# A change to a kernel

A Trainium2 kernel in raw Bass. Each change is traced through the code before it is run; then its result is given, and at the end why.

## The inputs

From the reference program:

~~~python
D_MODEL = 1024
BATCH = 1
SEQ = 256
DEPTH = 2
CHUNK = 64
N_META = 16
N_PAD = CHUNK - N_META
N_MIXERS = 2
RMS_EPS = 1e-6
L2_EPS = 1e-6
GDN_QK_HEADS = 8
GDN_V_HEADS = 16
GDN_HEAD_DIM = 128
GDN_CONV = 4
GDN_KEY_DIM = GDN_QK_HEADS * GDN_HEAD_DIM
GDN_VAL_DIM = GDN_V_HEADS * GDN_HEAD_DIM
GDN_QKV_DIM = 2 * GDN_KEY_DIM + GDN_VAL_DIM
GDN_IN = GDN_QKV_DIM + GDN_VAL_DIM + 2 * GDN_V_HEADS
ML_HEADS = 4
ML_QK_DIM = 128
ML_V_DIM = 256
ML_GATE_CAP = 15.0
ML_QK_TOT = ML_HEADS * ML_QK_DIM
ML_V_TOT = ML_HEADS * ML_V_DIM
ML_IN = 2 * ML_QK_TOT + 2 * ML_V_TOT + 2 * ML_HEADS
FFN_DIM = 2816
FFN_CONV = 3
N_GDN_LAYERS = (DEPTH + 1) // 2
N_ML_LAYERS = DEPTH // 2
CONV_WIDTH = 512
CONV_K = 3
SWA_HEADS = 8
SWA_KV_HEADS = 2
SWA_HEAD_DIM = 64
WINDOW = 128
SWA_BLOCK = 128
GLA_HEADS = 4
GLA_DK = 64
GLA_DV = 128
GLA_GATE_RANK = 16
GLA_GATE_TAU = 16.0
GLA_CHUNK = 64
MLA_HEADS = 4
MLA_Q_RANK = 256
MLA_KV_RANK = 128
MLA_NOPE = 64
MLA_ROPE = 32
MLA_V = 128
MLA_BLOCK = 128
def setup_inputs(seed=0):
    out = dict(first_inputs(seed))
    for name, value in second_inputs(seed + 1).items():
        if name != "x":
            out[name + "_2"] = value
    return out
def setup_inputs(seed=0):
    import zlib
    import numpy as np
    out = dict(_drawn_inputs(seed))
    spreads = {}
    factors = {'ev_sinks_2': 8.0,
     'od_gla_w_gate_2': 3.784,
     'od_gla_b_gate_2': 8.0,
     'od_gla_norm_g_2': 8.0,
     'od_mla_q_norm_g_2': 8.0,
     'od_mla_kv_norm_g_2': 8.0}
    for name, (base, spread) in spreads.items():
        noise = np.random.default_rng([zlib.crc32(name.encode()), seed]).standard_normal(out[name].shape)
        drawn = base * np.exp(spread * noise) if base else spread * noise
        out[name] = __import__('jax').numpy.asarray(drawn.astype(out[name].dtype))
    for name, factor in factors.items():
        out[name] = (out[name] * factor).astype(out[name].dtype)
    return out
~~~

## The kernel

This version passes the check below. Parts that the changes do not touch are left out, as marked.

~~~python
from contextlib import ExitStack
import numpy as np
import concourse.bass as bass
from concourse import mybir
from concourse.alu_op_type import AluOpType as ALU
F32 = mybir.dt.float32
F32R = mybir.dt.float32r
ACT = mybir.ActivationFunctionType
AX = mybir.AxisListType.X
P = 128
D = 1024
KC = D // P
N_META, SEQ = 16, 256
T1 = N_META + SEQ
T2 = SEQ
# ... lines 16 to 23 left out
GROWS = 48
# ... lines 25 to 36 left out
WORK = 6720
SLOTS = 4
AHEAD = 3
BLOCK = 8 * P
# ... lines 41 to 46 left out
    def mark(self, name):
        self.seen += 1
        base, turns = self.loop or (0, 1)
        self.table[name] = (base, self.seen, turns)
        return self.sem, 1
    def repeat(self, turns):
        return _Repeat(self, turns)
    def at(self, name, i=None):
        if not self.counted and name not in self.table:
            return self.sem, 1
        base, seen, turns = self.table[name]
        per_turn = self.table.get(("per turn", base), 0)
        if i is None:
            return self.sem, base + (turns - 1) * per_turn + seen
        return self.sem, i * per_turn + (base + seen)
class _Repeat:
# ... lines 63 to 69 left out
    def __exit__(self, *_):
        s = self.steps
        s.table[("per turn", self.base)] = s.seen
# ... lines 73 to 79 stand in the diff
]
AT, _n = {}, 0
for _name, _cols in PARAMS:
    AT[_name] = (_n, _n + _cols)
    _n += _cols
NPARAM = _n
NFIRST = AT["gdn_gates"][1]
CONSTS = [
    ("ident", 128), ("ones", 128), ("upto", 128), ("neg_chunk", P), ("levels", len(LEVELS) * P), ("level0_t", P),
# ... lines 89 to 95 left out
NCONST = _n
# ... lines 97 to 104 left out
NBLOCKS = _n
COUNT = {n: c for n, _, c in PHASES}
def constants():
    c = np.zeros((P, NCONST), np.float32)
    r, q = np.arange(P)[:, None], np.arange(P)[None]
    put = lambda name, a: c[:a.shape[0], CAT[name][0]:CAT[name][0] + a.shape[1]].__setitem__(slice(None), a)
# ... lines 111 to 124 left out
    put("parity", (r // HEAD_T % 2 == np.arange(2)[None]).astype(np.float32))
    put("strip", np.broadcast_to(np.isin(np.arange(63), (15, 47)), (P, 63)).astype(np.float32))
    put("pick", np.where(np.isin(r[:GROWS] - np.arange(16)[None], (0, 32)), 1.0, 0.0).astype(np.float32))
    cols = np.arange(GROWS)[None]
    put("qsum", np.where((cols % 32 < GV) & (cols % 32 // 2 == r[:GK]), GD * GD * RMS_EPS, 0.0).astype(np.float32))
    put("swa_mask", np.concatenate([np.where(q > r, 0, NEG).astype(np.float32), same], 1))
    put("mla_mask", np.concatenate([0 * same, same], 1))
    freq = 10000.0 ** (-np.arange(0, 32, 2, dtype=np.float32) / 32)
# ... lines 133 to 140 stand in the diff
def tile_blocks(w):
    n = w.shape[1] // P
    return w.reshape(KC, P, n, P).transpose(2, 1, 0, 3).reshape(n, P, BLOCK)
def wide_blocks(w):
    return w.reshape(-1, P, BLOCK)
SWAP = np.r_[16:32, 0:16]
def lay_out(a):
    f = FF
    stream = []
# ... lines 150 to 153 left out
        both = np.stack([gate.reshape(D, FC, P), up.reshape(D, FC, P)], 2).reshape(D, 2 * f)
# ... lines 155 to 159 left out
    both = np.stack([values.reshape(D, 4, P), inputs.reshape(D, 4, P)], 2).reshape(D, 1024)
# ... lines 161 to 180 left out
    stream = np.concatenate(stream, 0)
    assert stream.shape == (NBLOCKS, P, BLOCK)
    params = np.zeros((P, NPARAM), np.float32)
    def put(name, v):
        params[:v.shape[0], AT[name][0]:AT[name][1]] = v
    def per_tile(v):
        return v.reshape(v.shape[0], -1, P).transpose(2, 1, 0).reshape(P, -1)
    def rows(v):
        return v.reshape(-1, P).T
    put("norm_w", rows(a["norm_w"].reshape(8, D)))
    put("gdn_conv", per_tile(a["gdn_conv_w"][0]))
    put("gdn_norm", a["gdn_norm_w"][0][:, None])
    put("ml_norm", rows(a["ml_norm_w"]))
    for n in range(2):
        cw = np.concatenate([a["ffn_conv_w"][n], a["ffn_conv_b"][n][None]], 0)
# ... lines 196 to 202 stand in the diff
    for name in ("ln_mix", "ln_ffn"):
        put(name, rows(np.stack([a[name + "_g_2"], a[name + "_b_2"]], 1).reshape(4, D)))
    put("sinks", np.broadcast_to(a["ev_sinks_2"], (P, 8)))
    zero = np.zeros(GV, np.float32)
    put("gdn_a_log", np.concatenate([a["gdn_a_log"][0], zero, a["gdn_a_log"][0]])[:, None])
    put("gdn_dt", np.concatenate([a["gdn_dt_bias"][0], zero, a["gdn_dt_bias"][0]])[:, None])
    put("gdn_sign", np.concatenate([zero + 1, zero - 1, zero + 1])[:, None])
    put("ml_ib", a["ml_gate_b"][0, :4][:, None])
# ... lines 211 to 228 stand in the diff
    def sb(name, shape):
        return ctx.enter_context(nc.sbuf_tensor(name, shape, F32))
# ... lines 231 to 253 left out
    big, hf = shared("big", [P, 48, T1], "hf", [P, 48, T1])
    mix, mixr = shared("mix", [P, KC, T1], "mixr", [P, KC, T1])
    cv = sb("cv", [P, 8, T1])
    work = sb("work", [P, WORK])
    bank = [ctx.enter_context(nc.psum_tensor(f"bank{i}", [P, 512], F32)) for i in range(8)]
    def pv(name, k=0, n=1, rows=P):
        lo = AT[name][0] + k
        return par[0:rows, lo:lo + n]
    def cn(name, rows=P, lo=0, cols=None):
        a, b = CAT[name]
        return con[0:rows, a + lo:a + lo + cols if cols else b]
    ones, ident = cn("ones"), cn("ident")
# ... lines 266 to 283 left out
    def S(phase, engine):
        key = f"{phase}_{engine}"
        if key not in steps:
            steps[key] = Steps(sem(key), table, key)
        return steps[key]
    def sp_stream(sp):
# ... lines 290 to 292 left out
        sp.dma_start(par[:, 0:NFIRST], params[:, 0:NFIRST]).then_inc(first_loaded, 16)
        for s in range(SLOTS):
            if s == AHEAD:
                sp.dma_start(par[:, NFIRST:NPARAM], params[:, NFIRST:NPARAM]).then_inc(loaded, 16)
                sp.dma_start(con[:, :], consts).then_inc(con_loaded, 16)
            sp.dma_start(raw[:, s, :], stream[s]).then_inc(block_loaded[s], 16)
        rounds = NBLOCKS // SLOTS
        r0, r1 = PLAIN.start // SLOTS, -(-PLAIN.stop // SLOTS)
        for s in range(SLOTS):
# ... lines 302 to 305 left out
            sp.dma_start(raw[:, s, :], stream[SLOTS + s]).then_inc(block_loaded[s], 16)
        with sp.Fori(0, r0 - 1) as r:
            for s in range(SLOTS):
                sp.wait_ge(block_split, r * SLOTS + splits(SLOTS + s))
                sp.dma_start(raw[:, s, :], stream[r * SLOTS + (2 * SLOTS + s)]).then_inc(block_loaded[s], 16)
        for n in range(r0 * SLOTS, r1 * SLOTS):
# ... lines 312 to 315 left out
            sp.dma_start(raw[:, n % SLOTS, :], stream[n + SLOTS]).then_inc(block_loaded[n % SLOTS], 16)
        with sp.Fori(0, rounds - 1 - r1) as r:
            for s in range(SLOTS):
                sp.wait_ge(block_split, r * SLOTS + splits(r1 * SLOTS + s))
                sp.dma_start(raw[:, s, :], stream[r * SLOTS + ((r1 + 1) * SLOTS + s)]).then_inc(block_loaded[s], 16)
        for n in range(rounds * SLOTS, NBLOCKS):
            sp.wait_ge(block_split, splits(n - SLOTS))
            sp.dma_start(raw[:, n % SLOTS, :], stream[n]).then_inc(block_loaded[n % SLOTS], 16)
# ... lines 324 to 339 left out
    def split_all(engine, split, phase, lo=0, count=None):
# ... lines 341 to 356 left out
        mm = nc.tensor.matmul
# ... lines 358 to 378 left out
        def tile(j, i=0, between=None):
            g = g0 + j
            pe.wait_ge(block_split, i * 8 + splits(b0 + j))
            pe.wait_ge(bank_free, i * 8 + (g + 1))
            C = asked(j) if phase == "ml_in" else T
            for k in range(KC):
                if between and k == 6:
                    between(pe)
                last = three(bank[g % 8][:, C], (b0 + j) % SLOTS, k, xs[:, k, C], xs[:, KC + k, C], k == 0, k == KC - 1)
            last.then_inc(block_used, 1)
# ... lines 389 to 425 left out
        def rows(k, i=None, ms=range(8), done=True):
            at = k if i is None else i * 8 + k
            lo = n + k if i is None else i * 8 + (n + k)
            pe.wait_ge(block_split, (0 if i is None else i * 8) + splits(b0 + k))
            ready(pe, k, i)
            for m in ms:
                if k == 0 and i is None:
                    pe.wait_ge(bank_free, g0 + m + 1)
                    bank_ready(pe, (g0 + m) % 8)
                last = three(rhs_out(g0 + m, phase), (b0 + k) % SLOTS, m, hf[:, half[at] if i is None else at, T], hf[:, half[lo] if i is None else lo, T], k == 0, k == n - 1)
                if i is None and k == n - 1 and m < 7:
                    last.then_inc(*S("wide", "pe").mark(f"{phase}_m{m}"))
            if done:
                last.then_inc(block_used, 1)
# ... lines 440 to 466 left out
        nc.scalar.activation(dst, dst, ACT.Exp, scale=-0.5).then_inc(*S("norm", "act").mark(f"{name}_scale"))
    def first_pe(pe, name, g):
        own, w = head_v[:, 0:P], pv("gdn_gates", 0, KC * GROWS).rearrange("p (k n) -> p k n", k=KC)
        pe.wait_ge(*S("init", "pool").at("ones"))
# ... lines 471 to 494 left out
    def first_act(act, name, g):
# ... lines 496 to 499 left out
        for m in range(UNSCALED_ACT):
            nc.scalar.activation(mix[:, m, :], hs[:, m, :], ACT.Copy, scale=pv("norm_w", m)).then_inc(*S("norm", "act").mark(f"{name}_p{m}"))
# ... lines 502 to 505 left out
    def first_dve(dve, name, row):
# ... lines 507 to 510 left out
        for m in range(UNSCALED_ACT, KC):
            nc.vector.tensor_scalar(mix[:, m, :], hs[:, m, :], pv("norm_w", row * KC + m), None, ALU.mult).then_inc(*S("norm", "dve").mark(f"{name}_p{m}"))
# ... lines 513 to 567 left out
    def post_act(act, name, g, phase):
# ... lines 569 to 574 left out
        nc.scalar.activation(rs[:, 1, lo:T1], bank[g % 8][:, lo:T1], ACT.Ln, bias=eps_1, scale=1.0 / D).then_inc(*S("norm", "act").mark(f"{name}_ln"))
        act.wait_ge(*S("norm", "act").at(f"{name}_ln"))
        nc.scalar.activation(rs[:, 1, lo:T1], rs[:, 1, lo:T1], ACT.Exp, scale=-0.5).then_inc(*S("norm", "act").mark(f"{name}_scale"))
    def post_dve(dve, name, g, row, split):
        v, lo = S("norm", "dve"), POST_FIRST[name]
        def scaled(m):
            dve.wait_ge(*S("norm", "act").at(f"{name}_{m}"))
            nc.vector.tensor_scalar(y[:, m, lo:T1], bank[(g - 8 + m) % 8][:, lo:T1], pv("norm_w", row * KC + m), None, ALU.mult).then_inc(bank_free, 1)
        scaled(0)
        for m in range(1, FIRST_SUM):
# ... lines 585 to 587 left out
            nc.vector.tensor_tensor(sq[:, 0, lo:T1], sq[:, 0, lo:T1], sq[:, m, lo:T1], ALU.add).then_inc(*v.mark(f"{name}_sum{m}"))
# ... lines 589 to 593 left out
    def add_y(dve, name, m):
# ... lines 595 to 604 left out
        nc.vector.tensor_tensor(hs[:, m, t], hs[:, m, t], y[:, m, t], ALU.add).then_inc(*v.mark(f"{name}_h{m}"))
    def pair_sum(dve, name, m, T, lo=0):
        v = S("norm", "dve")
        dve.wait_ge(*S("norm", "act").at(f"{name}_{m}"))
        nc.vector.tensor_tensor(sq[:, m, lo:T], sq[:, m - 1, lo:T], sq[:, m, lo:T], ALU.add).then_inc(*v.mark(f"{name}_pair{m}"))
    def four_sum(dve, name, m, T, lo=0):
        v = S("norm", "dve")
        if m % 4 == 3:
            dve.wait_ge(*v.at(f"{name}_pair{m}"))
            nc.vector.tensor_tensor(sq[:, m, lo:T], sq[:, m - 2, lo:T], sq[:, m, lo:T], ALU.add).then_inc(*v.mark(f"{name}_four{m}"))
# ... lines 615 to 645 left out
    def next_act(act, post, name, row, g, phase):
        t = slice(PRE_FIRST[name], T1)
        split_hi(act, fourth(phase))
        for m in range(KC):
            act.wait_ge(*S("norm", "dve").at(f"{post}_h{m}"))
            nc.scalar.activation(xs[:, m, t], hs[:, m, t], ACT.Copy, scale=pv("norm_w", row * KC + m)).then_inc(*S("norm", "act").mark(f"{name}_hi{m}"))
# ... lines 652 to 765 left out
    def ffn_dve(dve, f, g0):
        st, a_, b0 = S("ffn", "dve"), S("ffn", "act"), FIRST_BLOCK[f"up{f}"]
        T = T1 if f < 2 else T2
        dve.wait_ge(*S("norm", "act").at(f"pre{2 * f + 1}_scale" if f < 2 else f"ln{2 * f - 4}v_scale"))
        def pair(j, i, base):
# ... lines 771 to 786 left out
            else:
# ... lines 788 to 793 left out
                nc.vector.scalar_tensor_tensor(cv[:, t % 8 + 1, 0:T2], tiles[1][0][:, 0:T2], w_bias[:, 2 * j + 1:2 * j + 2], cv[:, t % 8, 0:T2],
                                               ALU.add, ALU.mult).then_inc(bank_free, 2)
# ... lines 796 to 833 left out
    at = lambda ap, c: ap[:, CHUNKS[c][0]:CHUNKS[c][0] + CHUNKS[c][1]]
# ... lines 835 to 889 left out
    def gdn_gates_act(act):
        g, a_ = G["gdn_g"], S("gdn", "act")
        A = nc.scalar.activation
        rows = lambda name: pv(name, rows=GROWS)
        act.wait_ge(bank_free, 8 + g + 1)
        A(row_x, row_t, ACT.Identity, bias=rows("gdn_dt"), scale=rows("gdn_sign")).then_inc(*a_.mark("gate_x"))
# ... lines 896 to 899 left out
        A(row_t, row_t, ACT.Exp, scale=-1.0).then_inc(*a_.mark("e"))
        act.wait_ge(*a_.at("e"))
        A(row_t, row_t, ACT.Ln, bias=1.0).then_inc(*a_.mark("softplus"))
        A(identr[:, :], ident, ACT.Copy).then_inc(*a_.mark("identr"))
# ... lines 904 to 907 left out
        v, a_ = S("gdn", "dve"), S("gdn", "act")
# ... lines 909 to 913 left out
        pl, c0 = S("gdn", "pool"), CONV0["gdn_in"]
# ... lines 915 to 979 left out
        m, v, a_, pl = S("gdn", "pe"), S("gdn", "dve"), S("gdn", "act"), S("gdn", "pool")
        mm, tr = nc.tensor.matmul, nc.tensor.transpose
# ... lines 982 to 1287 left out
        v, a_ = S("gdn", "dve"), S("gdn", "act")
# ... lines 1289 to 1297 left out
        v, a_ = S("gdn", "dve"), S("gdn", "act")
# ... lines 1299 to 1301 left out
        m, v, a_, pl = S("gdn", "pe"), S("gdn", "dve"), S("gdn", "act"), S("gdn", "pool")
        A = nc.scalar.activation
# ... lines 1304 to 1310 left out
        A(rk_row, rk_row, ACT.Exp, scale=-0.5).then_inc(*a_.mark("rk"))
# ... lines 1312 to 1475 left out
        m, v, a_, pl = S("gdn", "pe"), S("gdn", "dve"), S("gdn", "act"), S("gdn", "pool")
        tt, ts, stt = nc.vector.tensor_tensor, nc.vector.tensor_scalar, nc.vector.scalar_tensor_tensor
# ... lines 1478 to 1633 left out
        m, v, a_, pl = S("gdn", "pe"), S("gdn", "dve"), S("gdn", "act"), S("gdn", "pool")
        tt = nc.gpsimd.tensor_tensor
# ... lines 1636 to 1698 left out
    def ml_gates_act(act, split):
        g, s, v = G["ml_in"], S("ml", "act"), S("ml", "dve")
        A = nc.scalar.activation
# ... lines 1702 to 1707 left out
        A(f_row, f_row, ACT.Identity, bias=pv("ml_fb", rows=MH)).then_inc(*s.mark("fb"))
        A(i_row, i_row, ACT.Identity, bias=pv("ml_ib", rows=MH)).then_inc(*s.mark("ib"))
        act.wait_ge(*s.at("fb"))
        A(f_row, f_row, ACT.Tanh, scale=1.0 / GATE_CAP).then_inc(*s.mark("tf"))
        act.wait_ge(*s.at("ib"))
        A(i_row, i_row, ACT.Tanh, scale=1.0 / GATE_CAP).then_inc(*s.mark("i"))
# ... lines 1714 to 1718 left out
        A(s_row, s_row, ACT.Exp, scale=-GATE_CAP).then_inc(*s.mark("ef"))
        act.wait_ge(*s.at("ef"))
        A(s_row, s_row, ACT.Ln, bias=1.0).then_inc(*s.mark("lf"))
# ... lines 1722 to 1730 left out
    def ml_gates_dve(dve):
        s, a_ = S("ml", "dve"), S("ml", "act")
        ts, stt, tt = nc.vector.tensor_scalar, nc.vector.scalar_tensor_tensor, nc.vector.tensor_tensor
# ... lines 1734 to 1747 left out
        nc.vector.tensor_tensor_scan(bsum_row, f_row, f_row, 0.0, ALU.add, ALU.min).then_inc(*s.mark("bsum"))
# ... lines 1749 to 1756 left out
        tt(m_row, cmax_row, bsum_row, ALU.add).then_inc(*s.mark("m"))
# ... lines 1758 to 1760 left out
        a_ = S("ml", "act")
# ... lines 1762 to 1792 left out
    def ml_weights_pe(pe, h):
        m, v, a_ = S("ml", "pe"), S("ml", "dve"), S("ml", "act")
# ... lines 1795 to 1798 left out
        nc.tensor.matmul(ML_B[:, Q0:T1], sel, work[:, 6 * T1 + Q0:7 * T1], start=True, stop=True).then_inc(*m.mark(f"rows{h}"))
# ... lines 1800 to 1804 left out
        m, v, a_ = S("ml", "pe"), S("ml", "dve"), S("ml", "act")
# ... lines 1806 to 1818 left out
        m, v, a_, pl = S("ml", "pe"), S("ml", "dve"), S("ml", "act"), S("ml", "pool")
# ... lines 1820 to 1831 left out
        m, a_ = S("ml", "pe"), S("ml", "act")
# ... lines 1833 to 1863 left out
        m, v, a_ = S("ml", "pe"), S("ml", "dve"), S("ml", "act")
        A = nc.scalar.activation
# ... lines 1866 to 1922 left out
    def ml_dve(dve):
        m, v, a_ = S("ml", "pe"), S("ml", "dve"), S("ml", "act")
        ts, stt, tt = nc.vector.tensor_scalar, nc.vector.scalar_tensor_tensor, nc.vector.tensor_tensor
# ... lines 1926 to 1943 left out
        def total(h):
# ... lines 1945 to 1948 left out
            stt(rden, d_sq, RMS_EPS * MV, ML_F[:, Q0:T1], ALU.mult, ALU.add).then_inc(*v.mark(f"t{h}"))
        def scaled(h):
            dve.wait_ge(*a_.at(f"rs{h}"))
            for d in range(2):
                stt(mix[:, 2 * h + d, Q0:T1], (ML_D, ML_E)[d][:, Q0:T1], pv("ml_norm", 2 * h + d), rden, ALU.mult, ALU.mult).then_inc(*v.mark(f"w{h}{d}"))
# ... lines 1954 to 1995 left out
    def ml_pool(pool):
        v, pl = S("ml", "dve"), S("ml", "pool")
        nc.gpsimd.memset(work[:, 5 * T1:7 * T1], 0.0).then_inc(*pl.mark("clear_rows"))
# ... lines 1999 to 2001 left out
        for h in range(MH):
            pool.wait_ge(*v.at(f"P{h}"))
            for b, (lo, n) in enumerate(JB):
                d = QLO[b] - lo
                o = pbuf[h % 2][0:n, OFF[b]:OFF[b] + n - d]
                nc.gpsimd.tensor_tensor(o, o, cn("upto")[0:n, d:n], ALU.mult).then_inc(*pl.mark(f"P{h}" if b == 2 else f"P{h}{b}"))
# ... lines 2008 to 2020 left out
        name, g, a_ = f"ln{n}", G[f"lm{n}"], S("norm", "act")
# ... lines 2022 to 2037 left out
    def ln_dve(dve, n, which, layer, phase, wide, split):
        name, g = f"ln{n}", G[f"lm{n}"]
        st, a_ = S("norm", "dve"), S("norm", "act")
# ... lines 2041 to 2043 left out
        for m in range(KC):
            wide_done(dve, wide, m)
            stt(yt(m), X(m), ALPHA, bank[(g - 8 + m) % 8][:, 0:T2], ALU.mult, ALU.add).then_inc(*st.mark(f"{name}_y{m}"))
            if 1 <= m < YSUM:
# ... lines 2048 to 2050 left out
                nc.vector.tensor_tensor(total, yt(0) if m == 1 else total, yt(m), ALU.add).then_inc(*st.mark(f"{name}_ysum{m}"))
# ... lines 2052 to 2065 left out
        for m in range(KC):
            stt(yt(m), bank[g % 8][:, 0:T2], -1.0 / D, yt(m), ALU.mult, ALU.add).then_inc(*st.mark(f"{name}_c{m}"))
# ... lines 2068 to 2098 left out
    def residual_act(act, n, which, layer):
        for m in range(KC):
            act.wait_ge(*S("norm", "dve").at(f"ln{n}_g{m}"))
            nc.scalar.activation(X(m), yt(m), ACT.Identity, bias=pv(which, (2 * layer + 1) * KC + m)).then_inc(*S("norm", "act").mark(f"ln{n}_x{m}"))
# ... lines 2103 to 2113 left out
    OD_C, OD_X = [_o(n) for n in (6, 7, 0, 1, 2, 3)], [_o(4), _o(5)]
# ... lines 2115 to 2126 left out
        bk, wb, a_ = od_bank(t), w_bias[:, t % 8:t % 8 + 1], S("od", "act")
        scale = OD_SCALE[OD_TILES[t]]
# ... lines 2129 to 2136 left out
    def od_copied(engine, t):
        engine.wait_ge(*((bank_free, 8 + G["od_in"] + t + 1) if t < OD_FIRST else S("od", "act").at(f"tile{t}")))
# ... lines 2139 to 2149 left out
    qrot = [work[0:96, 4160 + h * T2:4160 + (h + 1) * T2] for h in range(4)]
# ... lines 2151 to 2154 left out
    krr, tmp96 = work[0:96, 6208:6464], work[0:96, 6464:6720]
# ... lines 2156 to 2237 left out
        v, m, a_ = S("swa", "dve"), S("swa", "pe"), S("swa", "act")
        A = nc.scalar.activation
        b0 = FIRST_BLOCK["ev_in"]
        def tile(j):
            split_hi(act, b0 + j + TAIL)
            if j < 14 and j % 2 == 0:
                act.wait_ge(block_used, b0 + j + 1)
                A(cv[:, (j - 6) // 2, 0:T2], bank[4][:, 0:T2], ACT.Copy).then_inc(*S("ev", "act").mark(f"tile{j}"))
# ... lines 2246 to 2290 left out
    def even_dve(dve):
        v, m, a_, e = S("swa", "dve"), S("swa", "pe"), S("swa", "act"), S("ev", "dve")
        ts, stt, tt = nc.vector.tensor_scalar, nc.vector.scalar_tensor_tensor, nc.vector.tensor_tensor
# ... lines 2294 to 2300 left out
        def tile(j):
            if j < 14:
                split_lo(dve, b0 + j + TAIL)
            if 7 < j < 14 and j % 2:
                product(j)
            if j >= 14:
                dve.wait_ge(block_used, b0 + j + 1)
                dve.wait_ge(*v.at(f"z{j - 14}_2"))
                tt(mix[:, 4 + j - 14, 0:T2], cv[:, 4 + j - 14, 0:T2], bank[4 + j % 2][:, 0:T2], ALU.mult).then_inc(*e.mark(f"tile{j}"))
                split_lo(dve, b0 + j + TAIL)
        def taps(t):
# ... lines 2312 to 2315 left out
            for tap in (1, 2):
                dve.wait_ge(*v.at(f"z{t}_{tap - 1}"))
                stt(o[:, tap:], z[:, 0:T2 - tap], w[tap], o[:, tap:], ALU.mult, ALU.add).then_inc(*v.mark(f"z{t}_{tap}"))
        def masked(j):
# ... lines 2320 to 2327 left out
            for b in range(2):
                stt(pr[:, b * per:(b + 1) * per, :], bank[SCORE_BANKS[j][b]][:, :].rearrange("p (u w) -> p u w", u=per), 64 ** -0.5, mk,
                    ALU.mult, ALU.add).then_inc(*v.mark(f"s{j}_{b}"))
# ... lines 2331 to 2337 left out
        def weights(j):
# ... lines 2339 to 2343 left out
            tt(sm, sm, es, ALU.add).then_inc(*v.mark(f"sd{j}"))
# ... lines 2345 to 2380 left out
                tile(14 + t)
            low(4 + t)
# ... lines 2383 to 2389 stand in the diff
    QG = spare[:, 1024:1536].rearrange("p (t i) -> p t i", t=2)
    RR = spare[:, 1536:1568].rearrange("p (t g) -> p t g", t=2)
    KG = [y[:, 2 * s:2 * s + 2, 0:T2] for s in range(PH)]
    latent = big[:, 12:17, :].rearrange("p a b -> p (a b)")
    KP, QP = ([latent[:, 256 * (2 * s + o):256 * (2 * s + o) + 256].rearrange("p (t i) -> p t i", t=2) for s in range(2)] for o in range(2))
    gp = [last_tiles[:, h * 512:512 + h * 512] for h in range(4)]
# ... lines 2396 to 2402 stand in the diff
        mm = nc.tensor.matmul
        for part in parts:
            if part == 0:
                pe.wait_ge(*S("gla", "dve").at("qg"))
                pe.wait_ge(*S("gla", "act").at("vt1"))
                pe.wait_ge(*S("mla", "act").at("t1_1"))
            pe.wait_ge(*S("gla", "pool").at(f"k{part}"))
# ... lines 2410 to 2424 left out
            last.then_inc(*S("gla", "pe").mark(f"s{part}"))
    def gla_keys_act(act, parts):
        A, v, a_ = nc.scalar.activation, S("gla", "dve"), S("gla", "act")
# ... lines 2428 to 2438 left out
        v, tt = S("gla", "dve"), nc.vector.tensor_tensor
# ... lines 2440 to 2456 left out
                           ).then_inc(*v.mark(f"k{part}" if t and half else f"k{part}{t}{half}"))
    def gla_gate_pe(pe):
# ... lines 2459 to 2469 stand in the diff
        pe.wait_ge(*S("gla", "dve").at("la"))
        for t in range(2):
            o, w = OD_C[0][:, t * 256:(t + 1) * 256], slice(t * 128, (t + 1) * 128)
            mm(o[:, 0:128], LA[:, 0, w], upto, start=True, stop=True)
            mm(o[:, 128:256], LA[:, 0, w], ones, start=True, stop=False)
            last = mm(o[:, 128:256], LA[:, 1, w], upto, start=False, stop=True)
        last.then_inc(*S("gla", "pe").mark("b"))
    def gla_values_pe(pe):
        m = S("gla", "pe")
        od_copied(pe, OD_AT[7])
        pe.wait_ge(*S("mla", "act").at("v1"))
# ... lines 2481 to 2484 left out
    def gla_outputs_pe(pe):
        mm, m, v, a_ = nc.tensor.matmul, S("gla", "pe"), S("gla", "dve"), S("gla", "act")
        pe.wait_ge(*S("mla", "act").at("out1"))
# ... lines 2488 to 2492 left out
        for h in range(4):
            pe.wait_ge(*a_.at(f"sq{h}"))
            mm(GB[h][:, 0:T2], ones, gs[h], start=True, stop=True).then_inc(*m.mark(f"ss{h}"))
# ... lines 2496 to 2504 stand in the diff
        tile(7)
        mla_values_pe(pe)
# ... lines 2507 to 2523 left out
    def od_banks_read(pe, b):
        if bank[b] in OD_X:
            pe.wait_ge(*S("od", "act").at(f"tile{14 + OD_X.index(bank[b])}"))
        elif bank[b] in OD_C[0:2]:
            pe.wait_ge(*S("gla", "dve").at("y3"))
        else:
            pe.wait_ge(*S("gla", "act").at("l3"))
    def odd_act(act):
        m, a_, d, dp = S("gla", "pe"), S("gla", "act"), S("mla", "act"), S("mla", "pe")
        A = nc.scalar.activation
# ... lines 2534 to 2541 left out
        def exps(n):
            W = 128 * (n + 1)
            act.wait_ge(*S("mla", "dve").at(f"e{n}"))
# ... lines 2545 to 2547 left out
        def out_(n):
            act.wait_ge(*dp.at(f"o{n}"))
            A(mix[:, 0:4, n * 128:(n + 1) * 128], OD_C[1 - n][:, :].rearrange("p (t i) -> p t i", t=4), ACT.Copy
# ... lines 2551 to 2559 stand in the diff
        tile(2)
        squared(1)
# ... lines 2562 to 2567 stand in the diff
        act.wait_ge(*a_.at("abs"))
        A(LB, LB, ACT.Exp, scale=-1.0).then_inc(*a_.mark("e"))
# ... lines 2570 to 2576 stand in the diff
        A(decay_sum, g, ACT.Copy).then_inc(*a_.mark("b"))
        act.wait_ge(*dp.at("k"))
        for h in range(4):
            A(krot[h][0:64], MK[h], ACT.Copy).then_inc(*d.mark(f"k{h}"))
# ... lines 2581 to 2583 left out
        for j in range(2):
            A(vmla[:, j, :], OD_C[2 + j][:, :], ACT.Copy).then_inc(*d.mark(f"v{j}"))
# ... lines 2586 to 2596 left out
        def values():
            out_(1)
            act.wait_ge(*m.at("vt"))
            for j in range(2):
                A(vg[:, j, :], OD_C[2 + j][:, :], ACT.Copy).then_inc(*a_.mark(f"vt{j}"))
# ... lines 2602 to 2625 left out
        for h in range(4):
            act.wait_ge(*S("gla", "dve").at(f"o{h}"))
            high(4 + h)
    def odd_dve(dve):
        m, v, a_, pl = S("gla", "pe"), S("gla", "dve"), S("gla", "act"), S("gla", "pool")
        ts, stt, tt = nc.vector.tensor_scalar, nc.vector.scalar_tensor_tensor, nc.vector.tensor_tensor
        tile = lambda t: od_tile_dve(dve, t)
        keys = lambda *parts: gla_keys_dve(dve, parts)
        def masks():
            dve.wait_ge(*m.at(f"s{PARTS[-1]}"))
            dve.wait_ge(*pl.at("gp"))
            for h in range(4):
                for lo in (0, 64):
                    both = lambda ap: ap[lo:lo + 64].rearrange("p (b q) -> p b q", q=256)[:, :, lo:128]
                    mask = cn("upto")[lo:lo + 64, lo:128].unsqueeze(1).to_broadcast([64, 2, 128 - lo])
                    tt(both(gp[h]), both(GB[h][:, :]), mask, ALU.mult).then_inc(*v.mark(f"p{lo}{h}"))
                nc.vector.tensor_copy(gp[h][:, 128:256], GB[h][:, 128:256]).then_inc(*v.mark(f"p{h}"))
        def low(k):
            dve.wait_ge(*S("norm", "act").at(f"od_hi{k}"))
# ... lines 2645 to 2651 stand in the diff
        dve.wait_ge(*a_.at("abs"))
        ts(LA, OD_C[0].rearrange("p (b c) -> p b c", b=2), 0.0, 1.0 / 16, ALU.min, ALU.mult).then_inc(*v.mark("min"))
        dve.wait_ge(*v.at("min"))
# ... lines 2655 to 2661 stand in the diff
        groups = lambda ap: ap.rearrange("p t (g k) -> p t g k", k=GR)
        nc.vector.memset(RR[:, :, 0:1], 0.0).then_inc(*v.mark("r0"))
        nc.vector.tensor_copy(RR[:, :, 1:NG], groups(decay_sum)[:, :, 0:NG - 1, GR - 1]).then_inc(*v.mark("r"))
# ... lines 2665 to 2696 left out
        for h in range(4):
            dve.wait_ge(*v.at(f"y{h}"))
            stt(mix[:, 4 + h, 0:T2], go[h], pv("gla_norm"), big[:, 8 + h, 0:T2], ALU.mult, ALU.mult).then_inc(*v.mark(f"o{h}"))
        for k in range(4, 8):
            low(k)
    def odd_pool(pool):
        a_, pl = S("gla", "act"), S("gla", "pool")
        pool.wait_ge(block_used, used_after("down2"))
        for h in range(4):
# ... lines 2706 to 2711 stand in the diff
                if part == 0:
                    od_copied(pool, OD_AT[3])
                nc.gpsimd.tensor_tensor(KG[part], KG[part], big[:, 2:4, 0:T2], ALU.mult).then_inc(*pl.mark(f"k{part}"))
                continue
            od_copied(pool, OD_AT[1])
# ... lines 2717 to 2721 left out
                    nc.gpsimd.tensor_tensor(d, d, x, ALU.mult).then_inc(*pl.mark(f"k{part}" if t and half else f"k{part}{t}{half}"))
    cq = [cv[:, 1 + t, 0:T2] for t in range(2)]
# ... lines 2724 to 2731 stand in the diff
    mla_s = lambda n, k: work[:, 4096 + 8 * k + 4 * n:4100 + 8 * k + 4 * n]
    MK = [OD_C[1 - h // 2][0:64, (h % 2) * T2:(h % 2 + 1) * T2] for h in range(4)]
    def mla_norm_pe(pe):
        mm, a_ = nc.tensor.matmul, S("mla", "act")
        pe.wait_ge(*a_.at("sq2"))
        for t in range(2):
            mm(OD_C[1][:, 0:T2], ones, csq[t], start=(t == 0), stop=(t == 1))
        mm(OD_C[1][:, T2:2 * T2], ones, csq[2], start=True, stop=True).then_inc(*S("mla", "pe").mark("ss"))
    def mla_heads_pe(pe):
        m, v, a_, mm = S("mla", "pe"), S("mla", "dve"), S("mla", "act"), nc.tensor.matmul
# ... lines 2742 to 2770 stand in the diff
        last.then_inc(*S("mla", "pe").mark(f"s{n}"))
    def mla_transposes_pe(pe, n):
        W = 128 * (n + 1)
        pe.wait_ge(*S("mla", "dve").at(f"p{n}"))
        for j in range(n + 1):
            for u in range(4):
                last = nc.tensor.transpose(MS[n][j][:, u * 128:(u + 1) * 128], mla_p[n][:, u * W + j * 128:u * W + (j + 1) * 128], ident)
            last.then_inc(*S("mla", "pe").mark(f"t{n}_{j}"))
    def mla_outputs_pe(pe, n):
        pe.wait_ge(*S("mla", "act").at(f"t{n}_{n}"))
# ... lines 2781 to 2785 left out
        last.then_inc(*S("mla", "pe").mark(f"o{n}"))
    def mla_norm_act(act):
        m, a_ = S("mla", "pe"), S("mla", "act")
        A = nc.scalar.activation
        act.wait_ge(*m.at("ss"))
        for n, name in enumerate(("q", "kv")):
            A(crs[n], OD_C[1][:, n * T2:(n + 1) * T2], ACT.Ln, scale=1.0 / (256, 128)[n], bias=eps_1).then_inc(*a_.mark(f"l{name}"))
# ... lines 2793 to 2795 left out
    def mla_norm_dve(dve):
        v, a_ = S("mla", "dve"), S("mla", "act")
        stt, tt = nc.vector.scalar_tensor_tensor, nc.vector.tensor_tensor
        dve.wait_ge(*a_.at("rkv"))
        for t in range(2):
            stt(cq[t], big[:, 12 + t, 0:T2], pv("mla_qn", t), crs[0], ALU.mult, ALU.mult).then_inc(*v.mark(f"cq{t}"))
# ... lines 2802 to 2808 stand in the diff
        dve.wait_ge(*v.at("kr1"))
        for h in range(4):
            tt(krot[h][64:96], krr[64:96], tmp96[64:96], ALU.add).then_inc(*v.mark(f"kr{h + 2}"))
# ... lines 2812 to 2825 stand in the diff
        pr = mla_p[n].rearrange("p (u w) -> p u w", u=4)
        mask = cn("mla_mask")
# ... lines 2828 to 2830 left out
        for b in range(n + 1):
            nc.vector.scalar_tensor_tensor(pr[:, b * per:(b + 1) * per, :], MS[n][b][:, :].rearrange("p (u w) -> p u w", u=per), 96 ** -0.5, mk,
                                           ALU.mult, ALU.add).then_inc(*v.mark(f"s{n}_{b}"))
# ... lines 2834 to 2837 left out
    def mla_weights(dve, n):
# ... lines 2839 to 2841 left out
        dve.wait_ge(*S("mla", "act").at(f"e{n}_3"))
# ... lines 2843 to 2858 left out
        mm = nc.tensor.matmul
# ... lines 2860 to 2895 left out
    def last_norm_dve(dve):
        v, m, a_, g0 = S("last", "dve"), S("last", "pe"), S("last", "act"), G["down3"]
# ... lines 2898 to 2900 left out
        for c in range(2):
            for d in range(2):
                dve.wait_ge(*m.at(f"y{c}{d}"))
                dve.wait_ge(*a_.at(f"x{c}{d}"))
                nc.vector.tensor_tensor(last_out[c][d], acc(c, d), last_out[c][d], ALU.add).then_inc(*v.mark(f"y{c}{d}"))
# ... lines 2906 to 2913 left out
            for d in range(2):
                dve.wait_ge(*v.at(f"c{c}{d}"))
                stt(last_out[c][d], last_out[c][d], last_scale[c], last_beta[d], ALU.mult, ALU.add).then_inc(*v.mark(f"o{c}{d}"))
# ... lines 2917 to 2921 left out
        v, a_ = S("last", "dve"), S("last", "act")
# ... lines 2923 to 2945 left out
    def _(pool):
        nc.gpsimd.memset(head_v[:, :], 1.0).then_inc(*S("init", "pool").mark("ones"))
# ... lines 2948 to 2959 left out
    def _(act):
# ... lines 2961 to 3004 left out
        act.dma_start(MLAW, mla).then_inc(mla_loaded, 16)
# ... lines 3006 to 3103 left out
~~~

## The check

Each version is built for the chip and then run in the instruction-level simulator with its race detector on. The run must end, and the outputs must be finite and agree with the reference within bounds. A version can fail by a data race, a semaphore race, a deadlock, NaN or inf, wrong values, a read of memory that it has not written, or a refusal by the build. The simulator fills memory that was never written with NaN and refuses most reads of bytes that still belong to an earlier tile. The race detector takes semaphore waits and drains, with what follows from them, as order. Queue order serves between TensorE's matmuls and transposes, except in the row-tile case below; on another engine it does not order a compute instruction's write after an earlier compute instruction's read, whatever the distance. It also counts as data races, when nothing orders them, two engines on one PSUM bank and 32-partition quadrant, reads included; two matmuls from different row tiles of one tiling mode into one bank and quadrant; and two Pool instructions in which different Q7 cores both read or both write the same 16 partitions, the cores being counted from each operand's start partition. A wait on an engine's compute instruction covers its earlier compute instructions. Most reads of SBUF or PSUM bytes last written under another tensor's name are refused, padding included.

## Change 1, to the kernel above

~~~diff
--- before.py
+++ after.py
@@ -73,7 +73,7 @@
         s.seen, s.loop = self.base + self.turns * s.seen, None
 PARAMS = [
     ("norm_w", 8 * KC), ("gdn_gates", KC * GROWS), ("gdn_conv", 32 * 4), ("gdn_norm", 1), ("ml_norm", 8),
-    ("ffn0", 44 * 4), ("ffn1", 44 * 4), ("ev_conv", 4 * 3), ("gla_b", 2), ("gla_norm", 1),
+    ("ffn0", 44 * 4), ("ffn1", 44 * 4), ("ev_conv", 4 * 3), ("gla_norm", 1),
     ("mla_qn", 2), ("mla_kvn", 1), ("ln_mix", 2 * 2 * KC), ("ln_ffn", 2 * 2 * KC), ("sinks", 8),
     ("gdn_a_log", 1), ("gdn_dt", 1), ("gdn_sign", 1), ("ml_ib", 1), ("ml_fb", 1),
     ("gla_w", 256),
@@ -133,8 +133,8 @@
     ang = (np.arange(T2, dtype=np.float32)[:, None] * freq[None]).T
     cos, sin = np.ones((96, T2), np.float32), np.zeros((P, T2), np.float32)
     cos[64:80] = cos[80:96] = np.cos(ang)
-    sin[64:80], sin[80:96] = -np.sin(ang), np.sin(ang)
-    sin[96:128] = sin[64:96]
+    for h in range(4):
+        sin[32 * h:32 * h + 16], sin[32 * h + 16:32 * h + 32] = -np.sin(ang), np.sin(ang)
     put("cos", cos)
     put("sin", sin)
     return c
@@ -196,7 +196,6 @@
         both = np.stack([cw[:, :f].reshape(4, FC, P), cw[:, f:].reshape(4, FC, P)], 2).reshape(4, 2 * f)
         put(f"ffn{n}", per_tile(both))
     put("ev_conv", per_tile(a["ev_conv_w_2"][0]))
-    put("gla_b", rows(a["od_gla_b_gate_2"]))
     put("gla_norm", a["od_gla_norm_g_2"][0][:, None])
     put("mla_qn", rows(a["od_mla_q_norm_g_2"]))
     put("mla_kvn", rows(a["od_mla_kv_norm_g_2"]))
@@ -211,18 +210,18 @@
     put("ml_fb", a["ml_gate_b"][0, 4:][:, None])
     gates = np.concatenate([gw[:, 6160:], gw[:, 6144:6160], gw[:, 6160:]], 1)
     put("gdn_gates", gates.reshape(KC, P, GROWS).transpose(1, 0, 2).reshape(P, -1))
-    put("gla_w", a["od_gla_w_gate_2"][0])
+    put("gla_w", np.concatenate([a["od_gla_w_gate_2"][0], np.zeros((16, 256), np.float32), a["od_gla_b_gate_2"].reshape(1, 256)], 0))
     uq = a["od_mla_w_uq_2"][0]
-    swapped = uq.reshape(256, 4, 96)[:, :, np.r_[0:64, 64 + SWAP]].reshape(256, 384)
+    swapped = uq.reshape(256, 4, 96)[:, :, 64 + SWAP].reshape(256, P)
     ukv = a["od_mla_w_ukv_2"][0].reshape(P, 4, 192)
     mla = np.concatenate([uq.reshape(2, P, 384).transpose(1, 0, 2).reshape(P, -1),
-                          swapped.reshape(2, P, 384).transpose(1, 0, 2).reshape(P, -1),
+                          swapped.reshape(2, P, P).transpose(1, 0, 2).reshape(P, -1),
                           ukv[:, :, :64].reshape(P, 256), ukv[:, :, 64:].reshape(P, 512)], 1)
     last = np.concatenate([a["ln_ffn_g_2"][1], a["ln_ffn_b_2"][1]])[None]
     hs = np.concatenate([a["meta_tokens"], a["x"][0]], 0).T.reshape(KC, P, T1).transpose(1, 0, 2)
     return {name: np.ascontiguousarray(v) for name, v in dict(
         stream=stream, params=params, consts=constants(), mla=mla, last=np.broadcast_to(last, (P, 2 * D)), hs=hs.reshape(P, -1)).items()}
-SHAPES = dict(stream=(NBLOCKS, P, BLOCK), params=(P, NPARAM), consts=(P, NCONST), mla=(P, 2304), last=(P, 2 * D),
+SHAPES = dict(stream=(NBLOCKS, P, BLOCK), params=(P, NPARAM), consts=(P, NCONST), mla=(P, 1792), last=(P, 2 * D),
               hs=(P, KC * T1))
 def build(nc, stream, params, consts, mla, last_in, hs_in, out, table):
     ctx = ExitStack()
@@ -2383,7 +2382,6 @@
     GR, NG = 16, T2 // 16
     PH = 64 // GR
     PARTS = (0, 1, 2, 4, 5, 3)
-    diag = [work[:, 128 * t:128 * t + 128] for t in range(2)]
     LA, LB = (work[:, 256 + 512 * s:768 + 512 * s].rearrange("p (b c) -> p b c", b=2) for s in range(2))
     last_tiles = big[:, 33:48, :].rearrange("p a b -> p (a b)")
     decay_sum = last_tiles[:, 3072:3584].rearrange("p (t i) -> p t i", t=2)
@@ -2396,7 +2394,7 @@
     vg = last_tiles[:, 2048:3072].rearrange("p (b d) -> p b d", b=2)
     go = [sq[:, h, 0:T2] for h in range(4)]
     gs = [sq[:, 4 + h, 0:T2] for h in range(4)]
-    glow = big[0:16, 15, 0:T2]
+    glow, ONE_ROWS = big[0:64, 15, 0:T2], big[32:64, 15, 0:T2]
     GB = OD_C[2:6]
     GO = [OD_C[h // 2][:, h % 2 * T2:h % 2 * T2 + T2] for h in range(4)]
     def gla_scores_pe(pe, parts):
@@ -2459,11 +2457,9 @@
         mm = nc.tensor.matmul
         pe.wait_ge(bank_free, G["od_in"] + 8)
         od_copied(pe, 3)
-        pe.wait_ge(*S("gla", "act").at("diag"))
+        pe.wait_ge(*S("gla", "pool").at("one"))
         for j in range(2):
-            mm(OD_C[0][:, j * 256:(j + 1) * 256], glow[:, j * 128:(j + 1) * 128], pv("gla_w", 0, 256, 16), start=True, stop=False)
-            for t in range(2):
-                last = mm(OD_C[0][:, j * 256 + t * 128:j * 256 + t * 128 + 128], ones, diag[t], start=False, stop=(t == 1))
+            last = mm(OD_C[0][:, j * 256:(j + 1) * 256], glow[:, j * 128:(j + 1) * 128], pv("gla_w", 0, 256, 64), start=True, stop=True)
         last.then_inc(*S("gla", "pe").mark("gate"))
     def gla_cumulate_pe(pe):
         mm, upto = nc.tensor.matmul, cn("upto")
@@ -2496,9 +2492,9 @@
     def odd_pe(pe):
         tile = lambda t: od_tile_pe(pe, t)
         tile(4)
+        tile(5)
         gla_gate_pe(pe)
         mla_norm_pe(pe)
-        tile(5)
         tile(6)
         gla_cumulate_pe(pe)
         mla_heads_pe(pe)
@@ -2551,9 +2547,6 @@
               ).then_inc(*d.mark(f"out{n}"))
         def high(k):
             A(hf[:, OD_HALF[k], 0:T2], mix[:, k, 0:T2], ACT.Copy).then_inc(*S("norm", "act").mark(f"od_hi{k}"))
-        for t in range(2):
-            last = A(diag[t], ident, ACT.Copy, scale=pv("gla_b", t))
-        last.then_inc(*a_.mark("diag"))
         tile(0)
         tile(1)
         squared(0)
@@ -2562,6 +2555,7 @@
         squared(2)
         tile(3)
         tile(4)
+        tile(5)
         act.wait_ge(*m.at("gate"))
         g = OD_C[0].rearrange("p (b c) -> p b c", b=2)
         A(LB, g, ACT.Abs).then_inc(*a_.mark("abs"))
@@ -2570,7 +2564,6 @@
         act.wait_ge(*a_.at("e"))
         A(LB, LB, ACT.Ln, bias=1.0).then_inc(*a_.mark("ln"))
         mla_norm_act(act)
-        tile(5)
         residual_act(act, 1, "ln_ffn", 0)
         tile(6)
         act.wait_ge(*m.at("b"))
@@ -2645,7 +2638,7 @@
             tt(hf[:, OD_HALF[8 + k], 0:T2], mix[:, k, 0:T2], hf[:, OD_HALF[k], 0:T2].bitcast(F32), ALU.subtract
                ).then_inc(*S("norm", "dve").mark(f"od_lo{k}"))
         dve.wait_ge(*S("norm", "act").at("ln1v_scale"))
-        for t in range(5):
+        for t in range(6):
             tile(t)
         mla_rope_key(dve)
         dve.wait_ge(*m.at("gate"))
@@ -2655,7 +2648,6 @@
         dve.wait_ge(*a_.at("ln"))
         stt(LA, LB, -1.0 / 16, LA, ALU.mult, ALU.add).then_inc(*v.mark("la"))
         mla_norm_dve(dve)
-        tile(5)
         residual_dve(dve, 1, "ln_ffn", 0)
         tile(6)
         dve.wait_ge(*a_.at("b"))
@@ -2706,6 +2698,9 @@
             nc.gpsimd.memset(gp[h][64:128, :].rearrange("p (b q) -> p b q", q=256)[:, :, 0:64], 0.0
                              ).then_inc(*pl.mark("gp" if h == 3 else f"gp{h}"))
         pool.wait_ge(*pl.at("gp"))
+        od_copied(pool, 3)
+        nc.gpsimd.memset(ONE_ROWS, 1.0).then_inc(*pl.mark("one"))
+        pool.wait_ge(*pl.at("one"))
         for part in PARTS:
             pool.wait_ge(*a_.at(f"k{part}"))
             if part < PH:
@@ -2724,8 +2719,9 @@
     ckv = cv[:, 3, 0:T2]
     csq = [cv[:, 4 + t, 0:T2] for t in range(3)]
     crs = [cv[:, 7, 0:T2], rs[:, 1, 0:T2]]
-    MLAW = big[:, 24:33, :].rearrange("p a b -> p (a b)")[:, 0:2304]
-    MQ = OD_C[2:6]
+    MLAW = big[:, 24:33, :].rearrange("p a b -> p (a b)")[:, 0:1792]
+    HEADS = (3, 0, 1, 2)
+    MQ, MSWAP = OD_C[2:6], OD_C[5][:, T2:2 * T2]
     MS = (OD_C[0:1], OD_C[4:6])
     mla_p = [work[:, 0:512], work[:, 512:1536]]
     mla_t = [work[:, 2048:2560], work[:, 2560:3584]]
@@ -2742,29 +2738,29 @@
         pe.wait_ge(*v.at("ckv"))
         pe.wait_ge(mla_loaded, 16)
         od_copied(pe, 3)
-        for h in range(4):
-            for s in range(2):
-                for t in range(2):
-                    last = mm(MQ[h][0:96, s * T2:(s + 1) * T2], MLAW[:, 768 * s + 384 * t + 96 * h:768 * s + 384 * t + 96 * h + 96],
-                              cq[t], start=(t == 0), stop=(t == 1))
+        for t in range(2):
+            mm(MSWAP, MLAW[:, 768 + P * t:768 + P * t + P], cq[t], start=(t == 0), stop=(t == 1))
+        for h in HEADS:
+            for t in range(2):
+                last = mm(MQ[h][0:96, 0:T2], MLAW[:, 384 * t + 96 * h:384 * t + 96 * h + 96], cq[t], start=(t == 0), stop=(t == 1))
             last.then_inc(*m.mark(f"q{h}"))
         pe.wait_ge(*a_.at("rkv"))
         pe.wait_ge(*S("gla", "act").at("b"))
         for h in range(4):
-            last = mm(MK[h], MLAW[:, 1536 + 64 * h:1600 + 64 * h], ckv, start=True, stop=True)
+            last = mm(MK[h], MLAW[:, 1024 + 64 * h:1088 + 64 * h], ckv, start=True, stop=True)
         last.then_inc(*m.mark("k"))
     def mla_values_pe(pe):
         m, v, mm = S("mla", "pe"), S("mla", "dve"), nc.tensor.matmul
         pe.wait_ge(*v.at("q1"))
         for j in range(2):
-            last = mm(OD_C[2 + j][:, :], ckv[:, j * 128:(j + 1) * 128], MLAW[:, 1792:2304], start=True, stop=True)
+            last = mm(OD_C[2 + j][:, :], ckv[:, j * 128:(j + 1) * 128], MLAW[:, 1280:1792], start=True, stop=True)
         last.then_inc(*m.mark("v"))
     def mla_scores_pe(pe, n):
         W = 128 * (n + 1)
         per = 512 // W
         if n == 0:
             pe.wait_ge(*S("mla", "act").at("k3"))
-            pe.wait_ge(*S("mla", "dve").at("q3"))
+            pe.wait_ge(*S("mla", "dve").at(f"q{HEADS[-1]}"))
         for u in range(4):
             last = nc.tensor.matmul(MS[n][u // per][:, u % per * W:u % per * W + W], qrot[u][:, n * 128:(n + 1) * 128], krot[u][:, 0:W],
                                     start=True, stop=True)
@@ -2802,7 +2798,7 @@
         stt(ckv, big[:, 14, 0:T2], pv("mla_kvn"), crs[1], ALU.mult, ALU.mult).then_inc(*v.mark("ckv"))
     def mla_rope_key(dve):
         v, tt = S("mla", "dve"), nc.vector.tensor_tensor
-        cos, sin = cn("cos", 96), cn("sin", 96)
+        cos = cn("cos", 96)
         od_copied(dve, 3)
         tt(krr[64:96], big[64:96, 15, 0:T2], cos[64:96], ALU.mult).then_inc(*v.mark("kr0"))
         tt(tmp96[64:96], big[96:128, 15, 0:T2], cn("sin")[96:128], ALU.mult).then_inc(*v.mark("kr1"))
@@ -2812,14 +2808,15 @@
     def mla_rope_queries(dve):
         m, v = S("mla", "pe"), S("mla", "dve")
         tt = nc.vector.tensor_tensor
-        cos, sin = cn("cos", 96), cn("sin", 96)
-        for h in range(4):
+        cos = cn("cos", 96)
+        for n, h in enumerate(HEADS):
             dve.wait_ge(*m.at(f"q{h}"))
             tt(qrot[h], MQ[h][0:96, 0:T2], cos, ALU.mult).then_inc(*v.mark(f"qa{h}"))
-            dve.wait_ge(*v.at(f"q{h - 1}" if h else "kr5"))
-            tt(tmp96, MQ[h][0:96, T2:2 * T2], sin, ALU.mult).then_inc(*v.mark(f"qb{h}"))
+            dve.wait_ge(*v.at(f"q{HEADS[n - 1]}" if n else "kr5"))
+            own = slice(32 * h, 32 * h + 32)
+            tt(tmp96[64:96], MSWAP[own], cn("sin")[own], ALU.mult).then_inc(*v.mark(f"qb{h}"))
             dve.wait_ge(*v.at(f"qb{h}"))
-            tt(qrot[h], qrot[h], tmp96, ALU.add).then_inc(*v.mark(f"q{h}"))
+            tt(qrot[h][64:96], qrot[h][64:96], tmp96[64:96], ALU.add).then_inc(*v.mark(f"q{h}"))
     def mla_masked(dve, n):
         m, v, W = S("mla", "pe"), S("mla", "dve"), 128 * (n + 1)
         per = 512 // W
~~~

### Trace

1. Hunks in order.
 - PARAMS drops `gla_b` (2 columns).
 - `sin` is refilled for all four 32-row groups.
 - `put("gla_b")` goes.
 - `gla_w` grows to 33 rows with the bias at row 32. `swapped` shrinks to 128 columns. `mla` goes from 2304 to 1792 columns.
 - `diag` (work[:, 0:256]) goes.
 - `glow` becomes big[0:64, 15]; `ONE_ROWS` is big[32:64, 15].
 - `gla_gate_pe` waits on pool "one" and issues one K=64 matmul per j into OD_C[0].
 - PE, ACT and DVE move tile(5) before the gate; ACT loses its diag copies.
 - Pool gains `od_copied(pool, 3)`, a memset, mark "one" and a wait.
 - `HEADS` and `MSWAP` (OD_C[5], upper half) are new, and query matmuls, values offsets, the scores wait and the DVE rope follow them.

2. Parameter layout. `AT` is rebuilt from PARAMS and `NFIRST` is the end of "gdn_gates", ahead of the dropped entry, so the two DMAs of `par` still meet at NFIRST. `put` writes `params[:33, ...]`; rows 33 to 63 stay zero from `np.zeros((P, NPARAM))`. `pv("gla_w", 0, 256, 64)` reads par[0:64], all loaded. No printed line still names `gla_b`.

3. Gate arithmetic. Old: 16 rows of glow times w, plus ones.T @ diag[t], which adds b[128t + c] to every token. New: sum over rows 0 to 63. Rows 0-15 give the same product, rows 16-31 meet zero weights, row 32 gives 1.0 * b, and rows 33-63 give 1.0 * 0. For j=0 and j=1 the columns are 0:256 and 256:512, each start=True, stop=True. The second start clears the bank's bits but not its data, as the Trainium skill states for `first_mm` in its PSUM page, so the first half survives.

4. Can rows 16-31 be NaN, turning 0 * NaN into NaN? They belong to big[:, 15], which tile 3 fills. `mla_rope_key` reads rows 64:96 and 96:128 of the same tile after `od_copied(dve, 3)`, so the copy reaches partition 127 as well as glow at 0. The copy's own line is left out, as is the weight tile's padding. Nothing printed shows a partial copy; the remaining doubt stays on that line.

5. Ordering of the ones. The memset writes big[32:64, 15]; tile 3's copy writes the same bytes, and `od_copied(pool, 3)` precedes the memset on Pool. PE then waits on `S("gla", "pool").at("one")` before the matmul and also keeps `od_copied(pe, 3)`. The rope key's reads are on partitions 64 to 127, disjoint. `latent` (big[:, 12:17]) gives KP and QP columns 0 to 1024, and big[:, 15] begins at 816, so s=1, o=1 overlaps. Could such a write race the memset or the gate read? Pool's own part loop follows `pool.wait_ge(*pl.at("one"))`. ACT's visible use of the decay follows `act.wait_ge(*m.at("gate"))`, and the key work needs `decay_sum`, which comes after "b", hence after the gate. Closed.

6. Pool neighbours. The memset starts at partition 32 and the `gp` memsets at 64. Different cores on the same partitions would count as a race without a wait, but `pool.wait_ge(*pl.at("gp"))` is before and the "one" wait is after. Legal: SBUF memset, no PSUM operand.

7. Does the new wait close a cycle? Pool "one" needs tile 3's copy. ACT reaches tile(3) after `squared(2)`, before any gate wait. PE issues tile 4, tile 5, gate. ACT runs tile 4, tile 5, then waits "gate". DVE runs tiles 0 to 5, then rope key, then "gate". PE's tile 5 needs splits of its block, issued by earlier ACT and DVE tiles; no item of tile 5 needs the gate. Splits of blocks further on need at most slots that PE frees in tiles up to 5, and PE does those without waiting on "one". The `od_tile_*` bodies are partly left out, but all three queues have the same order 4, 5, gate. No cycle.

8. Banks of tile 5 against the gate. `OD_X` is `_o(4), _o(5)`, and `od_banks_read` pairs tile 14 with OD_X[0], so even tiles go to the first and odd to the second. OD_C[0] is `_o(6)`. Tile 5 and gate therefore use different banks, and the gate still waits `bank_free, G["od_in"] + 8`.

9. Removed diag: its ACT mark's only printed waiter was the gate, which now waits on "one". Step counts come from `mark`, so the remaining targets follow.

10. MLAW offsets: 2*384 = 768; + 2*128 = 1024; + 256 = 1280; + 512 = 1792. The code reads 768 + 128t, 1024 + 64h to 1280, and 1280:1792. The DMA uses the 1792-wide view of 9 * 272 = 2448. `64 + SWAP` per head gives 32 columns, head h at 32h, so MSWAP partition 32h + r is the swapped rope row r of head h.

11. Query matmuls. MSWAP closes its group in OD_C[5][:, 256:512], then HEADS[0] = 3 starts in OD_C[5][0:96, 0:256]. Clearing bits after the group has closed leaves its data. `q3` is incremented after both, so DVE's first wait covers MSWAP. Next come q0, q1, q2 in OD_C[2], OD_C[3], OD_C[4].

12. Does PE touch OD_C[5] while DVE still reads MSWAP for heads 0, 1, 2? After q2 PE writes MK in OD_C[1] and OD_C[0]. Values write OD_C[2] and OD_C[3] after DVE "q1"; DVE order 3, 0, 1 means MQ[0] and MQ[1] have been read by then. Head 2 reads OD_C[4] and OD_C[5]. Scores with n=0 wait `q2`, the last, and write OD_C[0]; n=1 uses OD_C[4:6]. The call order at the end of `odd_pe` is left out, but the n=0 wait is the one that formerly guarded the same banks with q3. Outside the DVE rope, printed lines hold no other wait on q3.

13. DVE rope. Head 3: `qa3` writes qrot[3]. Then wait "kr5" (last reader of tmp96 by the key), then tmp96[64:96] = MSWAP[96:128] * sin[96:128]. One input is PSUM, one SBUF, both starting at 96; the output starts at 64, the same kind of shift as `kr1`. Wait `qb3`, which covers qa3, then add qrot[3][64:96] and tmp96[64:96], both starting at 64. Head 0 waits q3 before overwriting tmp96; head 1 waits q0; the last, head 2, waits q1. Rows 0:64 keep q * cos with cos = 1; formerly sin there was 0, so values match.

14. `sin`: each group holds -sin then +sin, so rows 64:128 are as before and the key is unchanged. Rows 0:64 are now nonzero; their only printed reader is the new `qb`.

15. Weighing: every new write has a wait before its reads, and the arithmetic agrees. The riskiest access is DVE's late read of MSWAP in OD_C[5], closed by the wait on `q{HEADS[-1]}` in `mla_scores_pe`. Next is the K=64 read of big[0:64, 15], closed by "one" and `od_copied(pe, 3)`, with rows 16-31 resting on an unseen copy. The forecast is a pass.

Verdict before the run: it passes the check (chance of passing: 86 in 100).

### Result

The version passed the check. It also gave the right result on a Trainium2 chip.

## Why change 1 passed

A near version failed with a data race:

~~~text
PsumBankConflict: PSUM bank conflict (core 0): DVE READ(bank7) and the earlier PE WRITE(bank7) both use PSUM bank 7, partitions 0-31, and nothing orders them: the earlier instruction is PE instruction #8529 and engine DVE is only synchronized with PE instructions through #8523.
Prior Instruction I-13859 :  PE Matmult out=[dt.float32@bank7_set:[[512, 96], [1, 256]]] in=[dt.float32@cv_set+544:[[2176, 128], [1, 256]], dt.float32@big_set+7200:[[13056, 128], [1, 96]]] start_tensor_calc=False stop_tensor_calc=True tile_size=(128, 128) tile_position=(0, 0)  update:S[mla_pe]++1
[cut]
~~~

From that version to this one:

~~~diff
--- before.py
+++ after.py
@@ -2721,4 +2721,5 @@
     crs = [cv[:, 7, 0:T2], rs[:, 1, 0:T2]]
     MLAW = big[:, 24:33, :].rearrange("p a b -> p (a b)")[:, 0:1792]
+    HEADS = (3, 0, 1, 2)
     MQ, MSWAP = OD_C[2:6], OD_C[5][:, T2:2 * T2]
     MS = (OD_C[0:1], OD_C[4:6])
@@ -2740,5 +2741,5 @@
         for t in range(2):
             mm(MSWAP, MLAW[:, 768 + P * t:768 + P * t + P], cq[t], start=(t == 0), stop=(t == 1))
-        for h in range(4):
+        for h in HEADS:
             for t in range(2):
                 last = mm(MQ[h][0:96, 0:T2], MLAW[:, 384 * t + 96 * h:384 * t + 96 * h + 96], cq[t], start=(t == 0), stop=(t == 1))
@@ -2760,5 +2761,5 @@
         if n == 0:
             pe.wait_ge(*S("mla", "act").at("k3"))
-            pe.wait_ge(*S("mla", "dve").at("q3"))
+            pe.wait_ge(*S("mla", "dve").at(f"q{HEADS[-1]}"))
         for u in range(4):
             last = nc.tensor.matmul(MS[n][u // per][:, u % per * W:u % per * W + W], qrot[u][:, n * 128:(n + 1) * 128], krot[u][:, 0:W],
@@ -2809,8 +2810,8 @@
         tt = nc.vector.tensor_tensor
         cos = cn("cos", 96)
-        for h in range(4):
+        for n, h in enumerate(HEADS):
             dve.wait_ge(*m.at(f"q{h}"))
             tt(qrot[h], MQ[h][0:96, 0:T2], cos, ALU.mult).then_inc(*v.mark(f"qa{h}"))
-            dve.wait_ge(*v.at(f"q{h - 1}" if h else "kr5"))
+            dve.wait_ge(*v.at(f"q{HEADS[n - 1]}" if n else "kr5"))
             own = slice(32 * h, 32 * h + 32)
             tt(tmp96[64:96], MSWAP[own], cn("sin")[own], ALU.mult).then_inc(*v.mark(f"qb{h}"))
~~~

The tightest place is bank OD_C[5]. It holds `MSWAP` in its upper half and the head-3 query product in its lower half, and DVE reads `MSWAP` for every head. The version issues `MSWAP` first and then `for h in HEADS`, with `HEADS = (3, 0, 1, 2)`. The head-3 matmuls, PE's last writes to that bank in this function, therefore come before the mark `q3`. DVE's first wait is `dve.wait_ge(*m.at(f"q{h}"))` with h = 3, which covers both writers. Later query matmuls go to OD_C[2], OD_C[3] and OD_C[4].

The near version ran `for h in range(4)`. DVE waited on `q0` and read `MSWAP` in OD_C[5], while PE could still be issuing head 3 into the other half of that bank. The message fits: a DVE read and PE #8529 on bank7, with DVE synchronized only through #8523. Each head has two matmuls, so #8523 is likely the end of `q0` and #8529 the end of `q3`.

The rule is by bank and 32-partition quadrant, not by address. The check states it, and the Trainium skill's PSUM page says such pairs collide even at disjoint columns. The later reuse of the bank follows `f"q{HEADS[-1]}"`, DVE's last head.

The trace in hindsight. The forecast was right. Step 11 decided it: "`q3` is incremented after both, so DVE's first wait covers MSWAP". Step 15 instead named the later reuse, closed by the scores wait, as the riskiest; that is a real hazard, but not the one the near version met.



Steps 4, 7 and 12 rested on left-out lines: tile 3's copy, the `od_tile_*` bodies and the end of `odd_pe`. The pass settles the NaN doubt, the deadlock doubt and the order of reuse for the simulator, and the chip's result was right.

To carry over. When a shared operand is placed in a PSUM bank that another product also fills, check that the reader's first wait covers every TensorE write to that bank and quadrant that does not itself wait for the reader's reads, including those to other columns.
